# A change to a kernel

A Trainium2 kernel in raw Bass. Each change is traced through the code before it is run; then its result is given, and at the end why.

## The inputs

From the reference program:

~~~python
D_MODEL = 1024
BATCH = 1
SEQ = 256
DEPTH = 1
CHUNK = 64
ATT_HEADS = 8
HEAD_DIM = 64
ATT_WIDTH = ATT_HEADS * HEAD_DIM
LRU_WIDTH = D_MODEL - ATT_WIDTH
LRU_BLOCKS = 8
LRU_BLOCK_DIM = LRU_WIDTH // LRU_BLOCKS
CONV_WIDTH = 4
LRU_C = 8.0
Q_BLOCK = 128
N_GROUPS = 4
EXPERTS_PER_GROUP = 8
TOP_K_INNER = 2
D_EXPERT = 256
RMS_EPS = 1e-6
IN_SIZES = (ATT_WIDTH, ATT_WIDTH, ATT_WIDTH, ATT_HEADS, LRU_WIDTH, LRU_WIDTH)
IN_COLS = sum(IN_SIZES)
DEPTH_2 = 4
N_MIXERS = 3
D_FF = 2816
NORM_EPS = 1e-6
HALF_STEP = 0.5
ML_HEADS = 4
ML_DQK = D_MODEL // 8
ML_DV = D_MODEL // 4
ML_CHUNK = 64
ML_CONV = 4
ML_GATE_CAP = 15.0
ML_IN = 2 * ML_HEADS * ML_DQK + 2 * ML_HEADS * ML_DV + 2 * ML_HEADS
RW_HEAD = 64
RW_HEADS = D_MODEL // RW_HEAD
RW_LORA_W = 64
RW_LORA_A = 64
RW_LORA_G = 128
RW_LN_EPS = 64e-5
RT_HEADS = 4
RT_DK = D_MODEL // RT_HEADS
RT_DV = 2 * RT_DK
RT_CHUNK = 128
RT_ROPE_BASE = 10000.0
RT_IN = 2 * RT_HEADS * RT_DK + 2 * RT_HEADS * RT_DV
F32 = jnp.float32
def setup_inputs(seed=0):
    out = dict(first_inputs(seed))
    for name, value in second_inputs(seed + 1).items():
        if name != "x":
            out[name + "_2"] = value
    return out
def setup_inputs(seed=0):
    import zlib
    import numpy as np
    out = dict(_drawn_inputs(seed))
    spreads = {}
    factors = {'b_a': 8.0, 'b_x': 4.278, 'b_group': 2.821}
    for name, (base, spread) in spreads.items():
        noise = np.random.default_rng([zlib.crc32(name.encode()), seed]).standard_normal(out[name].shape)
        drawn = base * np.exp(spread * noise) if base else spread * noise
        out[name] = jnp.asarray(drawn.astype(out[name].dtype))
    for name, factor in factors.items():
        out[name] = (out[name] * factor).astype(out[name].dtype)
    return out
~~~

## The kernel

This version passes the check below. Parts that the changes do not touch are left out, as marked.

~~~python
from contextlib import ExitStack
import concourse.bass as bass
import numpy as np
from concourse import mybir
F32, F32R, I32 = mybir.dt.float32, mybir.dt.float32r, mybir.dt.int32
ACT, ALU = mybir.ActivationFunctionType, mybir.AluOpType
AX = mybir.AxisListType.X
P, T, D = 128, 256, 1024
KT, TT = D // P, T // P
RING, BANKS = 3, 4
PW = 256
EPS = 1e-6
# ... lines 13 to 22 left out
RW_HEADS, RW_N, RW_CHUNK = 16, 64, 64
# ... lines 24 to 74 left out
class Counts:
# ... lines 76 to 86 left out
        self.sums = 0
# ... lines 88 to 98 left out
    def crossed(self):
# ... lines 100 to 121 left out
def block_kernel(nc, d, out, consts, decays):
    ctx = ExitStack()
    with ctx:
        def sem(name):
            return ctx.enter_context(nc.semaphore(name))
# ... lines 127 to 179 left out
        bank_all, acc_all = (ctx.enter_context(nc.psum_tensor(f"{x}_all", [P, BANKS * 512], F32)) for x in ("bank", "acc"))
        bank, acc = ([x[:, i * 512:i * 512 + 512] for i in range(BANKS)] for x in (bank_all, acc_all))
# ... lines 182 to 198 left out
        turned = sem("turned")
# ... lines 200 to 226 left out
        def C(name, rows=P):
# ... lines 228 to 232 left out
        ident = C("ident")
# ... lines 234 to 242 left out
        def row_view(slot, rows=P, tiles=2):
# ... lines 244 to 293 left out
        def pe_wide_tok(pe, banks, slot, half):
            for t in range(TT):
                for k in range(KT // 2):
                    w, tok, x = slice(k * 2 * PW, k * 2 * PW + 2 * PW), slice(t * P, t * P + P), half * KT // 2 + k
# ... lines 298 to 303 left out
        def pe_narrow(pe, n, a, cols, tok, wait=None):
# ... lines 305 to 315 left out
        def pe_rows(pe, slot, k0, start, hi=mix_hi, lo=mix_lo):
            for k in range(2):
                for t in range(TT):
                    for half in range(2):
                        w, tok = slice(k * D + half * 512, k * D + half * 512 + 512), slice(t * P, t * P + P)
# ... lines 321 to 323 left out
        def pe_last_rows(pe, panels, ready, between=None):
            for t in range(TT):
                tok = slice(t * P, t * P + P)
# ... lines 327 to 347 left out
        def pe_project(pe, c, panels, columns, first=0, **more):
# ... lines 349 to 357 left out
        def act_high(act, c, t, scale, dst=act_hi):
            for j in range(KT // 2):
                act.wait_ge(turned, 8 * c.norms + 4 * t + j + 1)
# ... lines 361 to 368 left out
        def act_cross(act, c, g=None, dst=act_hi, low=True, late=True, home=None, deferred=False):
# ... lines 370 to 384 left out
            def spread(t):
                act.wait_ge(x_rstd, 2 * c.x_stats + t + 1)
                act.activation(diag[:, t, :], ident, ACT.Copy, scale=rstd[:, 2 + t:3 + t]).then_inc(diag_ready, 1)
# ... lines 388 to 436 left out
        def act_load(act, c, g):
            def spread(t):
                act.wait_ge(x_rstd, t + 1)
                act.activation(diag[:, t, :], ident, ACT.Copy, scale=rstd[:, 2 + t:3 + t]).then_inc(diag_ready, 1)
            def high(t):
                for j in range(KT // 2):
                    act.wait_ge(turned, 4 * t + max(j + 1, 4 * t * (j // 2)))
# ... lines 444 to 464 left out
        def dve_lower(dve, c, t, scale):
            for j in range(KT // 2):
                dve.wait_ge(norm_hi, 8 * c.norms + 4 * t + j + 1)
                for m in range(2):
                    k, tok = 2 * j + m, slice(t * P, t * P + P)
# ... lines 470 to 554 left out
        def dve_load(dve, c, g):
            def lower(t):
                for j in range(KT // 2):
                    dve.wait_ge(norm_hi, 4 * t + max(j + 1, 4 * t * (j // 2)))
                    for k in (2 * j, 2 * j + 1):
                        tok = slice(t * P, t * P + P)
# ... lines 561 to 616 left out
        def pe_turn(pe, c, t, low=True, quarter=None, n=None):
# ... lines 618 to 620 left out
            for k in range(KT):
# ... lines 622 to 634 left out
                if k % 2:
                    last.then_inc(turned, 1)
# ... lines 637 to 647 left out
            def wait(k):
                if k % 2 == 0:
                    pe.wait_ge(normed, 8 * (c.lows - 1) + 4 * t + k // 2 + 1)
            return wait
        def pe_half(pe, b, weights, t, wait=None, between=None):
            for k in range(KT):
# ... lines 654 to 657 left out
                w, tok = slice(k * PW, k * PW + PW), slice(t * P, t * P + P)
# ... lines 659 to 661 left out
        def pe_half_part(pe, b, weights, t, low):
            for k in range(KT):
                dst, w, tok = bank[b][:, t * PW:t * PW + PW], slice(k * PW, k * PW + PW), slice(t * P, t * P + P)
# ... lines 665 to 689 left out
        def pe_load(pe, c):
            p, n = c.p, c.n
            first, second = ((w_hi[:, q % RING, :], w_lo[:, q % RING, :]) for q in (p, p + 1))
            for t in range(TT):
                pe.wait_ge(diag_ready, t + 1)
                for k in range(KT):
                    last = pe.matmul(turn_place(c, t, k), X[:, t, k * P:k * P + P], diag[:, t, :], start=True, stop=True)
                    if k % 2:
                        last.then_inc(turned, 1)
# ... lines 699 to 943 left out
        for name, (first, rows) in VEC.items():
# ... lines 945 to 982 left out
        def pe_setup(pe):
# ... lines 984 to 990 left out
            pe.matmul(acc[3][:, 0:MIX_ROWS], rows_in[0:MIX_ROWS, 0, :], ident[0:MIX_ROWS, 0:MIX_ROWS], start=True,
# ... lines 992 to 997 left out
            def done(self, ins, key, rep=0):
                assert self.count == rep * self.size + self.at[key], (key, self.count)
                self.count += 1
                ins.then_inc(self.sem, 1)
            def wait(self, eng, key, rep=0):
                eng.wait_ge(self.sem, rep * self.size + self.at[key] + 1)
# ... lines 1004 to 1019 left out
        A_EV += [("turn", h) for h in range(4)] + [("scores", h) for h in range(4, 8)] + [("values", 0), ("values", 1)]
        A_EV += [("turn", 4), ("turn", 5), ("out", 0), ("values", 2), ("turn", 6), ("turn", 7), ("out", 1), ("values", 3)]
# ... lines 1022 to 1059 left out
        def pool_att(pool, c):
# ... lines 1061 to 1070 left out
            for odd, key in enumerate(("even", "odd")):
                rows = slice(0, ATT_HEADS) if odd else slice(64, 64 + ATT_HEADS)
                pick = ident[rows, (0 if odd else 64) + odd:(0 if odd else 64) + ATT_HEADS:2]
# ... lines 1074 to 1088 left out
        def pe_att(pe, c):
# ... lines 1090 to 1092 left out
            for j in range(VEC_TILES):
                last = pe.transpose(acc[0][:, j * P:j * P + P], rows_in[:, j, :], ident)
# ... lines 1095 to 1098 left out
            def done(last):
                last.then_inc(tensor_done, 1)
# ... lines 1101 to 1105 left out
            def scores(h):
# ... lines 1107 to 1113 left out
                for t, cols, at in ((1, T, 0), (0, P, T)):
                    pe.matmul(acc[h % 4][:, at:at + cols], qz[:, h, t * P:t * P + P], kz[:, h, 0:cols], start=True, stop=False)
                    last = pe.matmul(acc[h % 4][:, at + cols - P:at + cols], ident, C("neg_qk"), start=False, stop=True)
                done(last)
            def turn(h):
                b = result("turn", h)
                att_dve.wait(pe, ("probs", h))
                for j3, src in enumerate((T, 0, P)):
                    last = pe.transpose(b[:, j3 * P:j3 * P + P], probs[:, h % 4, src:src + P], ident)
                done(last)
            def values(pair):
                b = result("values", pair)
                for h2 in range(2):
                    head = 2 * pair + h2
                    wait_evacuated(pe, N["turn", head])
                    dst = b[64 * h2:64 * h2 + 64, :]
                    v = slice(64 * head, 64 * head + 64)
                    pe.matmul(dst[:, 0:T], v_tok[:, 0, v], probs_T[:, head % 4, 0:T], start=True, stop=False)
                    last = pe.matmul(dst[:, P:T], v_tok[:, 1, v], probs_T[:, head % 4, T:384], start=False, stop=True)
                done(last)
# ... lines 1134 to 1169 left out
            values(0)
            values(1)
# ... lines 1172 to 1174 left out
            values(2)
# ... lines 1176 to 1178 left out
            values(3)
            def ready(i):
                pe.wait_ge(lo_made, c.p + 13 + i)
                for pair in (2 * i, 2 * i + 1):
                    wait_evacuated(pe, N["values", pair])
            pe_last_rows(pe, [((c.p + 12 + i) % RING, mix_hi, mix_lo, 2 * i) for i in range(2)], ready)
            att_moved(c)
        def act_att(act, c):
# ... lines 1187 to 1229 left out
            def turned_copy(h):
                if h >= 4:
                    act.wait_ge(tensor_done, E["values", (h - 4) // 2])
                read(copy(probs_T[:, h % 4, :], got("turn", h)[:, 0:384]), "turn", h)
            def high(pair):
                att_act.done(copy(mix_hi[:, pair, :], got("values", pair)[:, 0:T]), ("high", pair))
# ... lines 1236 to 1297 left out
        def dve_att(dve, c):
# ... lines 1299 to 1338 left out
            def low(pair):
                att_act.wait(dve, ("high", pair))
                read(dve.tensor_tensor(mix_lo[:, pair, :], bank[N["values", pair] % BANKS][:, 0:T],
                                       mix_hi[:, pair, :].bitcast(F32), ALU.subtract), "values", pair)
# ... lines 1343 to 1442 left out
        HALF = P // 2
# ... lines 1444 to 1504 left out
        def pe_moe(pe, c):
            N, E = moe_places(c)
            parts, outs = moe_banks(c)
# ... lines 1508 to 1520 left out
            c.crossed()
# ... lines 1522 to 1525 left out
            def part(*key):
                return parts[MOE_USE[key] % 2]
# ... lines 1528 to 1534 left out
            def gather(r, half, b):
                cols = HALF if r == 3 else P
                pe.wait_ge(take_made, SPARSE.index(r) + 1)
# ... lines 1538 to 1555 left out
            for i, ranks in enumerate(((0, 1), (2,))):
                b = result("back", i)
                for j, r in enumerate(ranks):
                    for t in range(TT):
                        last = pe.transpose(b[:, j * T + t * P:j * T + t * P + P], moe_slot[:, r, t, :], ident)
                last.then_inc(tensor_done, 1)
            pe.wait_ge(router, 3)
            for j in range(4):
                b = result("share", j)
                for h in range(2):
                    e = 2 * j + h
                    for t in range(TT):
                        last = pe.matmul(b[:, h * T + t * P:h * T + t * P + P], combine[:, t, e:e + 1].to_broadcast([P, P]),
                                         ident, start=True, stop=True)
# ... lines 1570 to 1601 left out
            def turn(i):
                rows = HALF if EXEC[i][0] == 3 else P
                pe.wait_ge(product_ready, MOE_NTH[i])
                for m in range(2):
                    last = pe.transpose(part("G", i)[:, m * rows:m * rows + rows], gated[0:rows, i % 2, m * P:m * P + P],
                                        ident[0:rows, 0:rows])
# ... lines 1608 to 1611 left out
            def half_rows(i, half):
                r, e = EXEC[i]
                slot = MOE_PAN["D", i] % RING
                if half == 0:
                    rows_ready(i)
                    if e == 0:
                        s = SPARSE.index(r)
# ... lines 1619 to 1640 left out
            def scatter(s):
                r, last_one = SPARSE[s], s == 2
                for t in range(TT):
                    for half in range(2):
                        if t == 0:
                            pe.wait_ge(out_lo, 2 * s + half + 1)
                        to, cols = moe_back[:, r - 1, t * P:t * P + P], slice(half * 512, half * 512 + 512)
                        pe.matmul(acc[2 * t + half][:, :], to, moe_xhi[:, r - 1, cols], start=False, stop=False)
                        last = pe.matmul(acc[2 * t + half][:, :], to, moe_xlo[:, r - 1, cols], start=False, stop=last_one)
# ... lines 1650 to 1672 left out
        def act_moe(act, c):
# ... lines 1674 to 1676 left out
            parts, outs = moe_banks(c)
# ... lines 1678 to 1690 left out
            def part(*key):
                return parts[MOE_USE[key] % 2]
# ... lines 1693 to 1733 left out
            for i, (r, e) in enumerate(EXEC):
# ... lines 1735 to 1740 left out
                if i > 2:
                    ahead("D", i - 3)
                    if i - 3 in LAST_OF.values():
# ... lines 1744 to 1761 left out
        def dve_moe(dve, c):
# ... lines 1763 to 1766 left out
            parts, outs = moe_banks(c)
# ... lines 1768 to 1772 left out
            def first_of_max(dst, values, top_, width, rev, r):
                own(dve.tensor_tensor(dst, values, over(top_, TT, width), ALU.is_ge))
# ... lines 1775 to 1792 left out
            def part(*key):
                return parts[MOE_USE[key] % 2]
            def gather(r, half, b):
# ... lines 1796 to 1798 left out
                for j in range(4):
                    k = 4 * half + j
                    x = slice(k * P, k * P + cols)
                    to = moe_xhi[:, r - 1, k * P + HALF:k * P + P] if r == 3 else moe_xlo[:, r - 1, x]
                    last = dve.scalar_tensor_tensor(to, b[:, j * cols:j * cols + cols], vecs[:, g + k:g + k + 1],
# ... lines 1804 to 1904 left out
            def hidden_lo(i):
# ... lines 1906 to 1913 left out
                to = mix_hi[:, x, HALF:P] if r == 3 else mix_lo[:, x, 0:P]
                dve.tensor_tensor(to, part("G", i)[:, 0:2 * rows].rearrange("p (a b) -> p a b", a=2),
# ... lines 1916 to 1918 left out
            def outputs(i):
                r = EXEC[i][0]
                for half in range(2):
                    cols = slice(half * 512, half * 512 + 512)
                    dve.wait_ge(out_hi, 2 * SPARSE.index(r) + half + 1)
                    dve.tensor_tensor(moe_xlo[:, r - 1, cols], outs[half][:, :], moe_xhi[:, r - 1, cols].bitcast(F32),
                                      ALU.subtract).then_inc(out_lo, 1)
            for i in range(EXPERTS):
# ... lines 1927 to 1929 left out
                if i > 2:
                    ahead("D", i - 3)
                    if i - 3 in LAST_OF.values():
# ... lines 1933 to 1953 left out
        def final_crossed(c):
            c.crossed()
# ... lines 1956 to 2012 left out
        def dve_final(dve, c):
# ... lines 2014 to 2024 left out
            def scaled(t):
                dve.wait_ge(x_rstd, 2 * c.x_stats + t + 1)
                dve.wait_ge(x_summed_act, 2 * c.x_stats + t + 1)
                dve.wait_ge(turned, 8 * c.norms + 4 * t + 4)
# ... lines 2029 to 2129 left out
        def pe_ml(pe, c, r):
# ... lines 2131 to 2135 left out
            def done(last):
                last.then_inc(tensor_done, 1)
# ... lines 2138 to 2146 left out
            def decays(h):
                b = acc[h]
                for at, cols in ((0, T), (T, P)):
                    pe.matmul(b[:, at:at + cols], ident[:, h:h + 1].to_broadcast([P, P]), ml_nM[:, T - cols:T],
                              start=True, stop=False)
                    last = pe.matmul(b[:, at:at + P], ident, C("neg_st"), start=False, stop=True)
# ... lines 2153 to 2168 left out
            for t in range(TT):
                last = pe.matmul(b[0:4, t * P:t * P + P], ml_g[:, t, :], ident, start=True, stop=True)
# ... lines 2171 to 2174 left out
            for t in range(TT):
                last = pe.matmul(b[:, 4 * t:4 * t + 4], ml_nM[:, t * P:t * P + P], ident[:, 0:4], start=True, stop=True)
# ... lines 2177 to 2215 left out
            for j in range(4):
# ... lines 2217 to 2221 left out
                for m in range(2):
                    for t in range(TT):
                        k = 2 * j + m
                        last = pe.transpose(b[:, m * T + t * P:m * T + t * P + P], scratch[:, t, k * P:k * P + P], ident)
# ... lines 2226 to 2449 left out
        rt_dve = Steps("rt_dve", ["angle", "swapped"] + [f"rot{j}" for j in range(8)] + [f"S{h}" for h in range(4)]
# ... lines 2451 to 2483 left out
        def pe_rt(pe, c):
# ... lines 2485 to 2489 left out
            def done(last):
                last.then_inc(tensor_done, 1)
# ... lines 2492 to 2518 left out
            def turn(h):
                rt_dve.wait(pe, f"scaled{h}")
                for i in range(2):
                    b = result("turn", h, i)
                    for m in range(2):
                        for t in range(TT):
                            at = h % 2 * RT_DV + (2 * i + m) * P
                            last = pe.transpose(b[:, m * T + t * P:m * T + t * P + P], scratch[:, t, at:at + P], ident)
# ... lines 2527 to 2626 left out
        def dve_rt(dve, c):
# ... lines 2628 to 2650 left out
            def swapped():
                rt_act.wait(dve, "sin")
                own(dve.tensor_copy(rt_sc[:, 0, :], rt_cs[:, 1, :]))
                rt_dve.done(dve.tensor_copy(rt_sc[:, 1, :], rt_cs[:, 0, :]), "swapped")
                rt_dve.wait(dve, "swapped")
# ... lines 2656 to 2704 left out
            swapped()
# ... lines 2706 to 2750 left out
        L, CHUNKS = RW_CHUNK, T // RW_CHUNK
        (rw_s0,) = layout("rw_low", ("s0", [P, 8, T]), at=scratch_at)
        (rw_g,) = layout("rw_gate", ("g", [P, 8, T]), at=scratch_at + 8192)
        rw_hxr, rw_k, rw_v, rw_a, rw_w, rw_tmp, rw_end, rw_norm, rw_mean, rw_var, rw_ka = layout(
            "rw", ("hxr", [P, 3, 8, T]), ("k", [P, 8, T]), ("v", [P, 8, T]),
            ("a", [P, 8, T]), ("w", [P, 8, T]), ("tmp", [P, 2, 512]), ("end", [P, 8, CHUNKS]), ("norm", [P, TT, 16]),
            ("mean", [P, CHUNKS, 8]), ("var", [P, CHUNKS, 8]), ("ka", [P, 8]))
        rw_lora_hi = nc.alloc_sbuf_tensor_at("rw_lora_hi", [P, 3, T], F32R, offset=work0 + 7 * 8192)
        rw_lora_lo = nc.alloc_sbuf_tensor_at("rw_lora_lo", [P, 3, T], F32R, offset=gain_at)
        rw_h, rw_xx, rw_r = (rw_hxr[:, j, :, :] for j in range(3))
        rw_lora = rw_w[:, 0:3, :]
        rw_bonus, rw_ak, rw_rb, rw_rk = layout("rwm", ("bonus", [P, 8, T]), ("ak", [P, CHUNKS, 512]),
                                               ("rb", [P, 8, T]), ("rk", [P, 8, T]), at=act_at)
        (rw_S,) = layout("rws", ("S", [P, 2, 512]), at=gain_at)
        chunked = lambda a: a[:, :, :].rearrange("p (c x) t -> p c (x t)", c=CHUNKS)
# ... lines 2766 to 2778 left out
        RW_EV += [(x, ch) for ch in range(CHUNKS) for x in ("A", "V2", "K", "B2", "K2")]
        for l in range(1, 6):
            RW_EV += [(x, ch, l) for x in "ZU" for ch in range(CHUNKS)]
        for ch in range(CHUNKS):
# ... lines 2783 to 2787 left out
        RW_RES = {k: j for j, k in enumerate(k for k in RW_EV if k[0] not in ("A", "K", "rhs", "S", "Z"))}
        rw_L = [rw_tmp[:, 0, :], rw_tmp[:, 1, :], rw_S[:, 0, :], rw_S[:, 1, :]]
        RW_PAIR = {"A": slice(0, 2 * 512), "K": slice(2 * 512, 4 * 512)}
        def rw_pair(x, i):
            return acc_all[:, RW_PAIR[x]].rearrange("p (k i s) -> p k i s", i=2, s=RW_N)[:, :, i, :]
        RW_PARTS = {ch: [(ch,)] if ch < 3 else [(3, 0), (3, 1)] for ch in range(CHUNKS)}
        RW_DVE = ["xx"] + [("kprime", j) for j in range(4)] + ["kk", "b+", "a-", "prod", "tilde", "bonus"] + [(x, ch) for ch in range(CHUNKS) for x in ("A", "K", "Y0")]
        for l in range(1, 5):
            RW_DVE += [("Y", ch, l) for ch in range(CHUNKS)]
        for ch in range(CHUNKS):
            RW_DVE += [("low", ch - 3)] * (ch >= 3)
            RW_DVE += [("centre", ch - 1), ("var", ch - 1)] * (ch >= 1)
            RW_DVE += [("out", 1), ("low", 1), ("scale", 2)] if ch == 3 else [("S", ch, 0), ("S", ch, 1)]
            RW_DVE += [("scale", ch - 1)] * (1 <= ch < 3) + [("out", 0)] * (ch == 2)
        RW_DVE += [("centre", 3, 0), ("centre", 3, 1), ("var", 3, 0), ("var", 3, 1), ("out", 2)]
        RW_DVE += [("scale", 3, 0), ("scale", 3, 1), ("low", 2), ("out", 3, 0), ("low", 3, 0), ("out", 3, 1), ("low", 3, 1)]
        rw_dve = Steps("rw_dve", RW_DVE)
        RW_ACT = [("m", j) for j in range(4)] + ["e+", "end", "e-", "fill"] + [("Z", ch, l) for l in range(1, 6) for ch in range(CHUNKS)]
        for ch in range(CHUNKS):
# ... lines 2807 to 2812 stand in the diff
        def rw_moved(c):
            c.p += 14; c.n += len(RW_RES); c.e += len(RW_EV)
        def rw_set(x):
            return (mix_hi, mix_lo) if RW_MIXES.index(x) % 2 else (act_hi, act_lo)
        def rw_mix(x):
            return rw_a if x in "ka" else rw_s0
        def rw_cols(part):
            return (0, 8) if len(part) == 1 else (4 * part[1], 4 * part[1] + 4)
        def sp_rw(sp, c):
            w = d["rw_w_rkv_2"][0].rearrange("i (k p) c -> i p k c", p=P)
            def project(x, i):
                for j in range(4):
                    p = c.p + RW_PAN[x] + j
                    sp_panel(sp, p, p % RING, [(col_view(p % RING), w[i, :, :, j * PW:j * PW + PW])])
            project("k", 1)
            p = c.p + RW_PAN["l1"]
            v = col_view(p % RING)
            sp.wait_ge(lo_made, p - (RING - 1))
            sp.dma_start(v[:, :, 64:128], d["rw_a1_2"][0].rearrange("(k p) c -> p k c", p=P)).then_inc(rw_extra, 16)
# ... lines 2832 to 2845 left out
        def pe_rw(pe, c):
            pe_cross(pe, c, low=False)
            N, E = rw_places(c)
            def B(*key):
                pe_result_free(pe, N[key])
                return bank[N[key] % BANKS]
            def done(last):
                last.then_inc(tensor_done, 1)
            def mix_ready(x):
                i = RW_MIXES.index(x)
                def wait(k):
                    if k % 2 == 0:
                        pe.wait_ge(rw_mlow, 4 * i + k // 2 + 1)
                return wait
            def project(x, panels=range(4)):
                hi, lo = rw_set(x)
                for j in panels:
                    p = c.p + RW_PAN[x] + j
                    pe.wait_ge(lo_made, p + 1)
                    B(x, j)
# ... lines 2866 to 2869 left out
            for x in "wag":
                b = B("l1", x)
# ... lines 2872 to 2879 left out
            b = B("sum")
# ... lines 2881 to 2889 left out
            for i, x in enumerate("wag"):
                pe.wait_ge(rw_lora_low, i + 1)
                for j in range(4):
                    b = B("l2", x, j)
# ... lines 2894 to 2899 left out
            rw_pool.wait(pe, "norm")
            for j in range(4):
                b = B("norm", j)
                for m in range(2):
                    for t in range(TT):
                        k = 2 * j + m
                        for par in range(2):
                            last = pe.matmul(b[64 * par:64 * par + 64, m * T + t * P:m * T + t * P + P],
                                             rw_norm[:, t, 2 * k + par:2 * k + par + 1].to_broadcast([P, RW_N]), ident,
                                             start=True, stop=True)
                done(last)
            project("r", range(1, 4))
            project("v")
            rw_dve.wait(pe, "prod")
            for j in range(4):
                b = B("bonus", j)
                done(pe.matmul(b[:, :], C("head_ones"), rw_s0[:, 2 * j:2 * j + 2, :].rearrange("p a t -> p (a t)"),
                               start=True, stop=True))
            def each(k0=0, k1=8):
# ... lines 2919 to 2939 stand in the diff
                    if l == 1:
                        rw_dve.wait(pe, ("A", 3) if ch < 2 else ("K", 3))
                    rw_dve.wait(pe, ("Y", ch, l - 1) if l > 1 else ("Y0", ch))
                    for k, rows in each():
                        last = pe.matmul(acc[ch][rows, k * L:k * L + L], rw_L[ch][rows, k * L:k * L + L], rw_xx[rows, k, tok],
                                         start=True, stop=True)
                    done(last)
                for ch in range(CHUNKS):
                    b = B("U", ch, l)
                    rw_act.wait(pe, ("Z", ch, l))
                    for k, rows in each():
# ... lines 2951 to 2962 stand in the diff
                return lambda rows, k: a[rows, k, ch * L:ch * L + L]
            def small(a):
                return lambda rows, k: a[rows, k * L:k * L + L]
            def state(ch):
                return lambda rows, k: rw_S[rows, ch % 2, k * L:k * L + L]
            def turn(*part):
                b = B("turn", *part)
                rw_dve.wait(pe, ("scale", *part))
                k0, k1 = rw_cols(part)
                for k, rows in each(k0, k1):
                    last = pe.matmul(b[rows, k * L:k * L + L], rw_Y[rows, part[0], k * L:k * L + L], ident[rows, rows],
                                     start=True, stop=True)
                done(last)
# ... lines 2976 to 2988 stand in the diff
                    rw_act.wait(pe, ("rhs", ch, half))
                    for k, rows in each(4 * half, 4 * half + 4):
                        last = pe.matmul(b[rows, k % 4 * L:k % 4 * L + L], rw_inv[rows, ch, k * L:k * L + L],
                                         rw_rhs[rows, k * L:k * L + L], start=True, stop=True)
                    done(last)
                if ch >= 2:
# ... lines 2995 to 3006 stand in the diff
                    done(last)
# ... lines 3008 to 3014 stand in the diff
                rw_dve.wait(pe, ("low", 3, j // 2) if t else ("low", 1))
                for half in halves:
                    for k in range(2):
                        w = slice(k * D + half * 512, k * D + half * 512 + 512)
                        w_high, w_low = (w_hi[:, p % RING, w], w_lo[:, p % RING, w]) if j < 3 else (a[:, w] for a in home_of(RW_HOME))
                        last = split_product(pe, acc[2 * t + half][:, :], mix_hi[:, 2 * j + k, tok], mix_lo[:, 2 * j + k, tok],
                                             w_high, w_low, j == t and k == 0, j == 3 and k == 1)
                    if j == 3:
                        last.then_inc(tensor_done if t == half == 1 else acc_done, 1)
                return last
            rw_act.wait(pe, ("rhs", 3, 1))
            out_rows(0, 0)
            turn(2)
            out_rows(1, 0)
            turn(3, 0)
            turn(3, 1)
            out_rows(2, 0)
            done(out_rows(1, 1))
            done(out_rows(0, 1))
# ... lines 3034 to 3041 left out
        def act_rw(act, c):
# ... lines 3043 to 3051 left out
            def high(x, quarters=range(4)):
                i = RW_MIXES.index(x)
# ... lines 3054 to 3072 left out
            def k_copies(j):
                b = got("k", j)
                act.activation(rw_k[:, 2 * j:2 * j + 2, :], b[:, :].rearrange("p (m t) -> p m t", m=2), ACT.Copy)
                for m in range(2):
                    k = 2 * j + m
                    act.activation(rw_v[:, k, :], b[:, m * T:m * T + T], ACT.Copy, scale=V("k_k", k))
# ... lines 3079 to 3087 left out
            def blend(j):
                if j >= 2:
                    rw_dve.wait(act, ("kprime", j - 2))
# ... lines 3091 to 3093 left out
                for m in range(2):
                    k = 2 * j + m
                    last = act.activation(rw_tmp[:, j % 2, m * T:m * T + T], rw_a[:, k, :], ACT.Identity, scale=V("k_a", k),
# ... lines 3097 to 3124 left out
            second("a", rw_a, "a0")
# ... lines 3126 to 3137 left out
            rw_dve.wait(act, "xx")
# ... lines 3139 to 3141 left out
            rw_act.done(act.activation(rw_end[:, :, :], rw_w[:, :, L - 1::L], ACT.Exp, scale=-KAPPA), "end")
# ... lines 3143 to 3148 left out
            rw_dve.wait(act, "kk")
            for j in range(4):
                b = got("v", j)
                read(act.activation(rw_v[:, 2 * j:2 * j + 2, :], b[:, :].rearrange("p (m t) -> p m t", m=2), ACT.Copy),
                     "v", j)
                ahead(13 + j, E["v", j])
            rw_dve.wait(act, "tilde")
            diagonal = C("ident2").unsqueeze(1).to_broadcast([P, 8 * CHUNKS, L])
            rw_act.done(act.activation(rw_inv[:, :, :].rearrange("p c (k s) -> p (c k) s", s=L), diagonal, ACT.Copy), "fill")
            rw_dve.wait(act, "bonus")
            for ch in range(CHUNKS):
                for x, dst in (("V2", rw_v), ("B2", rw_a), ("K2", rw_k)):
                    b = got(x, ch)
                    read(act.activation(dst[:, :, ch * L:ch * L + L], b[:, :].rearrange("p (k s) -> p k s", s=L), ACT.Copy),
                         x, ch)
            for l in range(1, 6):
                for ch in range(CHUNKS):
                    act.wait_ge(tensor_done, E["Z", ch, l])
                    rw_act.done(act.activation(rw_Z[:, ch, :], acc[ch][:, :], ACT.Copy), ("Z", ch, l))
            def square(*part):
                k0, k1 = rw_cols(part)
                cols = slice(k0 * L, k1 * L)
                rw_dve.wait(act, ("centre", *part))
                rw_act.done(act.activation(rw_Z[:, part[0], cols], rw_Y[:, part[0], cols], ACT.Square), ("square", *part))
            def high_out(*part):
                k0, k1 = rw_cols(part)
                rw_dve.wait(act, ("out", *part))
                rw_act.done(act.activation(mix_hi[:, k0:k1, part[0] * L:part[0] * L + L],
                                           rw_Y[:, part[0], k0 * L:k1 * L].rearrange("p (k s) -> p k s", s=L), ACT.Copy),
                            ("high", *part))
            for ch in range(CHUNKS):
# ... lines 3180 to 3207 left out
        def dve_rw(dve, c):
# ... lines 3209 to 3216 left out
            def mixed(x, k, tok):
                return dve.scalar_tensor_tensor(rw_mix(x)[:, k, tok], rw_xx[:, k, tok], V("mu", 8 * RW_MU[x] + k),
                                                rw_h[:, k, tok], ALU.mult, ALU.add)
            def mix(x):
                i, reuse = RW_MIXES.index(x), {"a": "k", "g": "w", "r": "g", "v": "r"}
                for q in range(4):
                    if x in reuse:
                        dve.wait_ge(rw_mlow, 4 * RW_MIXES.index(reuse[x]) + q + 1)
# ... lines 3225 to 3227 left out
            def low(x, quarters=range(4)):
                hi, lo = rw_set(x)
                for q in quarters:
                    two = slice(2 * q, 2 * q + 2)
                    dve.wait_ge(rw_mhi, 4 * RW_MIXES.index(x) + q + 1)
# ... lines 3233 to 3276 left out
            rw_dve.done(last, "xx")
# ... lines 3278 to 3281 left out
            for j in range(4):
                two = slice(2 * j, 2 * j + 2)
                rw_act.wait(dve, ("m", j))
                rw_dve.done(dve.tensor_tensor(rw_k[:, two, :], rw_k[:, two, :],
                                              rw_tmp[:, j % 2, :].rearrange("p (m t) -> p m t", m=2), ALU.mult), ("kprime", j))
            dve.wait_ge(rw_mixed, 24)
            for j in range(4):
                b = got("norm", j)
                two = slice(2 * j, 2 * j + 2)
                last = dve.tensor_tensor(rw_h[:, two, :], rw_v[:, two, :], b[:, :].rearrange("p (m t) -> p m t", m=2),
# ... lines 3292 to 3295 left out
            rw_dve.done(dve.tensor_tensor(rw_a[:, :, :], rw_a[:, :, :], rw_h[:, :, :], ALU.mult), "kk")
# ... lines 3297 to 3299 left out
            rw_dve.wait(dve, "kk")
            rw_dve.done(dve.tensor_tensor(rw_a[:, :, :], rw_a[:, :, :], rw_xx[:, :, :], ALU.mult), "b+")
            ahead(10)
            rw_act.wait(dve, "e-")
            kk, e = (a[:, :, :].rearrange("p k (c s) -> p k c s", s=L) for a in (rw_h, rw_w))
            for k in range(KT):
                dve.tensor_scalar(kk[:, k, :, 0:1], kk[:, k, :, 0:1], -1.0, None, ALU.mult)
                last = dve.scalar_tensor_tensor(kk[:, k, :, 1:L], kk[:, k, :, 1:L], -1.0, e[:, k, :, 0:L - 1],
                                                ALU.mult, ALU.mult)
            rw_dve.done(last, "a-")
            ahead(11)
            dve.wait_ge(rw_mlow, 24)
            for j in range(4):
                wait_evacuated(dve, N["r", j])
                for k in (2 * j, 2 * j + 1):
                    last = dve.scalar_tensor_tensor(rw_s0[:, k, :], rw_r[:, k, :], V("r_k", k), rw_k[:, k, :],
                                                    ALU.mult, ALU.mult)
            rw_dve.done(last, "prod")
            ahead(12)
            ahead(13)
            rw_dve.wait(dve, "prod")
            dve.tensor_tensor(rw_k[:, :, :], rw_k[:, :, :], rw_xx[:, :, :], ALU.mult)
            rw_dve.done(dve.tensor_tensor(rw_r[:, :, :], rw_r[:, :, :], rw_w[:, :, :], ALU.mult), "tilde")
            ahead(14)
            ahead(15)
            for j in range(4):
# ... lines 3326 to 3330 left out
                last = dve.tensor_tensor(rw_bonus[:, two, :], b[:, :].rearrange("p (m t) -> p m t", m=2), rw_v[:, two, :],
# ... lines 3332 to 3334 left out
            rw_dve.done(dve.nop(), "bonus")
            rw_dve.wait(dve, "tilde")
            def mask(name):
                return C(name).unsqueeze(1).to_broadcast([P, 8, L])
            def eight(a):
                return a.rearrange("p (k s) -> p k s", s=L)
            def turned_inverse(ch):
                return dve.transpose(rw_xx[:, :, ch * L:ch * L + L], eight(rw_inv[:, ch, :]))
# ... lines 3343 to 3350 left out
            for ch in range(CHUNKS):
                tok = slice(ch * L, ch * L + L)
                dve.wait_ge(tensor_done, E["A", ch])
                dve.copy_predicated(eight(rw_inv[:, ch, :]), mask("level0").bitcast(I32), rw_pair("A", 0))
                dve.tensor_tensor(eight(rw_L[ch]), rw_pair("A", 0), mask("strict"), ALU.mult)
                rw_dve.done(dve.tensor_tensor(rw_rb[:, :, tok], rw_pair("A", 1), mask("incl"), ALU.mult), ("A", ch))
                dve.wait_ge(tensor_done, E["K", ch])
                dve.tensor_tensor(eight(rw_ak[:, ch, :]), rw_pair("K", 0), mask("strict"), ALU.mult)
                rw_dve.done(dve.tensor_tensor(rw_rk[:, :, tok], rw_pair("K", 1), mask("incl"), ALU.mult), ("K", ch))
                rw_dve.wait(dve, ("A", ch))
                rw_dve.done(turned_inverse(ch), ("Y0", ch))
            for l in range(1, 6):
                for ch in range(CHUNKS):
                    b = got("U", ch, l)
                    read(dve.copy_predicated(eight(rw_inv[:, ch, :]), mask(f"level{l}").bitcast(I32), eight(b[:, :])), "U", ch, l)
                    if l < 5:
                        wait_evacuated(dve, N["U", ch, l])
                        rw_dve.done(turned_inverse(ch), ("Y", ch, l))
# ... lines 3369 to 3372 left out
            def centre(*part):
                k0, k1 = rw_cols(part)
                ch = part[0]
                y = eight(rw_Y[:, ch, k0 * L:k1 * L])
# ... lines 3377 to 3381 left out
                rw_dve.done(dve.scalar_tensor_tensor(y, spread(mean, k1 - k0), -1.0 / RW_N, y, ALU.mult, ALU.add),
                            ("centre", *part))
            def var(*part):
                k0, k1 = rw_cols(part)
                rw_act.wait(dve, ("square", *part))
                rw_dve.done(dve.tensor_reduce(rw_var[:, part[0], k0:k1], eight(rw_Z[:, part[0], k0 * L:k1 * L]), AX, ALU.add),
                            ("var", *part))
            def scale(*part):
                k0, k1 = rw_cols(part)
                y = eight(rw_Y[:, part[0], k0 * L:k1 * L])
                rw_pool.wait(dve, ("rstd", *part))
                rw_dve.done(dve.tensor_tensor(y, y, spread(rw_var[:, part[0], k0:k1], k1 - k0), ALU.mult), ("scale", *part))
            def out(*part):
                k0, k1 = rw_cols(part)
                ch = part[0]
                tok = slice(ch * L, ch * L + L)
                y = eight(rw_Y[:, ch, k0 * L:k1 * L])
                b = got("turn", *part)
                rw_pool.wait(dve, "bonus")
                read(dve.tensor_tensor(y, eight(b[:, k0 * L:k1 * L]), rw_g[:, k0:k1, tok], ALU.mult), "turn", *part)
                wait_evacuated(dve, N[("turn", *part)])
                rw_dve.done(dve.tensor_tensor(y, y, rw_bonus[:, k0:k1, tok], ALU.add), ("out", *part))
            def low_out(*part):
                k0, k1 = rw_cols(part)
                rw_act.wait(dve, ("high", *part))
                rw_dve.done(dve.tensor_tensor(mix_lo[:, k0:k1, part[0] * L:part[0] * L + L], eight(rw_Y[:, part[0], k0 * L:k1 * L]),
                                              mix_hi[:, k0:k1, part[0] * L:part[0] * L + L].bitcast(F32), ALU.subtract), ("low", *part))
            def state(ch, half):
# ... lines 3410 to 3418 left out
                rw_dve.done(last, ("S", ch, half))
            for ch in range(CHUNKS):
# ... lines 3421 to 3454 left out
        def pool_rw(pool, c):
# ... lines 3456 to 3464 left out
            rw_dve.wait(pool, "bonus")
# ... lines 3466 to 3475 left out
            for ch in range(CHUNKS):
                for part in RW_PARTS[ch]:
                    k0, k1 = rw_cols(part)
                    v = rw_var[:, ch, k0:k1]
                    rw_dve.wait(pool, ("var", *part))
# ... lines 3481 to 3493 left out
        at = 0
# ... lines 3495 to 3575 left out
~~~

## The check

Each version is built for the chip and then run in the instruction-level simulator with its race detector on. The run must end, and the outputs must be finite and agree with the reference within bounds. A version can fail by a data race, a semaphore race, a deadlock, NaN or inf, wrong values, a read of memory that it has not written, or a refusal by the build. The simulator fills memory that was never written with NaN and refuses most reads of bytes that still belong to an earlier tile.

## Change 1, to the kernel above

~~~diff
--- before.py
+++ after.py
@@ -2807,6 +2807,7 @@
             RW_ACT += [("rhs", ch, 0), ("rhs", ch, 1)] + [("square", ch - 1)] * (ch >= 1) + [("high", ch - 2)] * (ch >= 2)
         RW_ACT += [("square", 3, 0), ("square", 3, 1), ("high", 2), ("high", 3, 0), ("high", 3, 1)]
         rw_act = Steps("rw_act", RW_ACT)
+        rw_crossed = sem("rw_crossed")
         rw_pool = Steps("rw_pool", ["ka", "norm", "bonus"] + [("rstd", *p) for ch in range(CHUNKS) for p in RW_PARTS[ch]])
         def rw_places(c):
             return {k: c.n + j for k, j in RW_RES.items()}, {k: c.e + j for k, j in RW_DONE.items()}
@@ -2919,21 +2920,25 @@
                 for k in range(k0, k1):
                     for par in range(2):
                         yield k, slice(64 * par, 64 * par + 64)
+            def swapped(rows):
+                return slice(64 - rows.start, 128 - rows.start)
             rw_dve.wait(pe, "tilde")
             for ch in range(CHUNKS):
                 tok = slice(ch * L, ch * L + L)
-                for x, left in (("A", rw_a), ("V2", rw_v), ("K", rw_k), ("B2", rw_a), ("K2", rw_k)):
-                    if x in RW_PAIR:
-                        if ch:
-                            rw_dve.wait(pe, (x, ch - 1))
-                        for k, rows in each():
-                            out = acc_all[rows, RW_PAIR[x]].rearrange("p (k i s) -> p k i s", i=2, s=L)
-                            last = pe.matmul(out[:, k, :, :], left[rows, k, tok], rw_hxr[rows, 0:3:2, k, tok], start=True, stop=True)
-                    else:
-                        b = B(x, ch)
-                        for k, rows in each():
-                            last = pe.matmul(b[rows, k * L:k * L + L], left[rows, k, tok], ident[rows, rows], start=True, stop=True)
-                    done(last)
+                for x, left, y, turned in (("A", rw_a, "V2", rw_v), ("K", rw_k, "B2", rw_a), (None, None, "K2", rw_k)):
+                    if x and ch:
+                        rw_dve.wait(pe, (x, ch - 1))
+                    b = B(y, ch)
+                    for k, rows in each():
+                        if x:
+                            to = rows if x == "A" else swapped(rows)
+                            out = acc_all[to, RW_PAIR[x]].rearrange("p (k i s) -> p k i s", i=2, s=L)
+                            last_x = pe.matmul(out[:, k, :, :], left[rows, k, tok], rw_hxr[rows, 0:3:2, k, tok], start=True, stop=True)
+                        to = rows if y == "B2" else swapped(rows)
+                        last_y = pe.matmul(b[to, k * L:k * L + L], turned[rows, k, tok], ident[rows, rows], start=True, stop=True)
+                    if x:
+                        done(last_x)
+                    done(last_y)
             for l in range(1, 6):
                 for ch in range(CHUNKS):
                     tok = slice(ch * L, ch * L + L)
@@ -2951,12 +2956,19 @@
                         at = (rows, ch, slice(k * L, k * L + L))
                         last = pe.matmul(b[rows, k * L:k * L + L], rw_Z[at], rw_inv[at], start=True, stop=True)
                     done(last)
-            def parts(half, b, left, right, start, stop):
+            def parts(half, b, left, right, start, stop, crossed=False):
                 for k, rows in each(4 * half, 4 * half + 4):
-                    at = slice(k % 4 * L, k % 4 * L + L)
-                    last = pe.matmul(b[rows, at], left(rows, k), right(rows, k), start=start and k == 4 * half,
+                    at, of = slice(k % 4 * L, k % 4 * L + L), swapped(rows) if crossed else rows
+                    last = pe.matmul(b[rows, at], left(of, k), right(of, k), start=start and k == 4 * half,
                                      stop=stop and k == 4 * half + 3)
                 return last
+            from_v = [(x, ch, half) for ch in range(CHUNKS)
+                      for x in (("k", "rk", "ak") if ch < 3 else ("rk",)) for half in range(2)]
+            def values(x, ch, half, b, left, at):
+                last = parts(half, b, left, chunk_of(rw_v, at), True, False, True)
+                last.then_inc(rw_crossed, 1)
+            def values_in(x, ch, half):
+                pe.wait_ge(rw_crossed, from_v.index((x, ch, half)) + 1)
             def local(a, ch):
                 return lambda rows, k: a[rows, ch, k * L:k * L + L]
             def chunk_of(a, ch):
@@ -2976,13 +2988,14 @@
             for ch in range(CHUNKS):
                 for half in range(2):
                     if ch == 0:
-                        done(parts(half, acc[half], local(rw_ak, 0), chunk_of(rw_v, 0), True, True))
+                        done(parts(half, acc[half], local(rw_ak, 0), chunk_of(rw_v, 0), True, True, True))
                     else:
                         rw_dve.wait(pe, ("S", ch - 1, half))
+                        values_in("ak", ch - 1, half)
                         done(parts(half, acc[half], chunk_of(rw_h, ch), state(ch), False, True))
                 if ch < 3:
                     for half in range(2):
-                        parts(half, acc[2 + half], chunk_of(rw_k, ch), chunk_of(rw_v, ch), True, False)
+                        values("k", ch, half, acc[2 + half], chunk_of(rw_k, ch), ch)
                 for half in range(2):
                     b = B("u", ch, half)
                     wait_evacuated(pe, N["U", ch, 5])
@@ -2995,12 +3008,14 @@
                     turn(ch - 2)
                 y = [B("y", ch, half) for half in range(2)]
                 for half in range(2):
-                    parts(half, y[half], chunk_of(rw_rk, ch), chunk_of(rw_v, ch), True, False)
+                    values("rk", ch, half, y[half], chunk_of(rw_rk, ch), ch)
                 for half in range(2):
                     wait_evacuated(pe, N["u", ch, half])
                     if ch < 3:
+                        values_in("k", ch, half)
                         done(parts(half, acc[2 + half], chunk_of(rw_a, ch), small(rw_u), False, True))
                 for half in range(2):
+                    values_in("rk", ch, half)
                     last = parts(half, y[half], chunk_of(rw_rb, ch), small(rw_u), False, ch == 0)
                     if ch:
                         last = parts(half, y[half], chunk_of(rw_r, ch), state(ch), False, True)
@@ -3008,7 +3023,7 @@
                 if ch < 3:
                     for half in range(2):
                         rw_act.wait(pe, ("rhs", ch, half))
-                        parts(half, acc[half], local(rw_ak, ch + 1), chunk_of(rw_v, ch + 1), True, False)
+                        values("ak", ch, half, acc[half], local(rw_ak, ch + 1), ch + 1)
             def out_rows(j, t, halves=(0, 1)):
                 p, tok = c.p + RW_PAN["out"] + j, slice(t * P, t * P + P)
                 pe.wait_ge(lo_made, p + 1)
~~~

### Trace

1. Hunks in order.
   - (a) New semaphore `rw_crossed`.
   - (b) The A/V2/K/B2/K2 loop is merged into pairs (A,V2), (K,B2), (none,K2). V2, K and K2 now write the opposite 64 partitions through `swapped(rows)`. It touches `acc_all`, the rotating `bank`s and `tensor_done`.
   - (c) `parts` gains `crossed`, which takes both operands from the opposite half. `from_v`, `values` and `values_in` count `rw_crossed`.
   - (d) The first `ak` product of chunk 0 is crossed. `ak` and `k` go through `values`, in acc[0..1] and acc[2..3].
   - (e) `rk` goes through `values` into the y banks, with waits before the products that add to them.
   - (f) The next chunk's `ak` goes through `values`.

2. Names. `for x, left, y, turned in` makes `turned` local to `pe_rw` and hides the semaphore. Would some line of `pe_rw` want the semaphore? `pe_cross(pe, c, low=False)` is another function and takes the outer name. The printed part of `pe_rw` has no other use. `y` is a string only inside the loop and is rebound by `y = [B("y", ch, half) ...]` before its later reads. `last_x` is read only under `if x`. `swapped(slice(0,64))` is slice(64,128), and `swapped(slice(64,128))` is slice(0,64).

3. Operand legality in the merged loop. `left[rows, k, tok]` and `rw_hxr[rows, 0:3:2, k, tok]` both start at `rows.start`. The output starts at `to.start`, 0 or 64. That is a 64-row, 64-column tile at (0,0), (0,64), (64,0) or (64,64). The Trainium skill's TensorE page takes the row position from the operands and the column position from the output, at multiples of 32, and lets the two compose. Output size is 2*64 = 128 columns per k. For k=3 it spans columns 384..511, and for k=4 columns 512..639, so each stays in one bank. Closed.

4. Completion count. `RW_EV += [(x, ch) ... for x in ("A", "V2", "K", "B2", "K2")]`. The new loop calls done(last_x), done(last_y) as A,V2, then K,B2, then K2, which is the same order and five increments per chunk. The last A matmul is issued just before the last V2 matmul, and the TensorE page says matmuls complete in program order. The counts agree.

5. Does taking `B(y, ch)` before the A matmuls make a cycle? Results go V2,B2,K2 per chunk over four banks. Relative to V2 of chunk 0: V2 of chunk 2 is number 6 and needs number 2 (K2 of chunk 0); B2 of chunk 2 needs number 3 (V2 of chunk 1). Those are freed by ACT, whose loop waits only on tensor results already issued. Chunk 0's first results wait on banks of the "bonus" matmuls, which DVE reads before `rw_dve.done(dve.nop(), "bonus")`, ahead of its wait for A. For A of chunk 1, `rw_dve.wait(pe, ("A", 0))` needs only A of chunk 0; K of chunk 1 likewise needs K of chunk 0. No cycle.

6. In-place overwrites by ACT. V2 overwrites `rw_v` for that chunk after E[V2], when all V2 reads have completed. B2 overwrites `rw_a` after E[B2]; A and B2, the readers of `rw_a`, are earlier. K2 overwrites `rw_k` after E[K2]; K and K2 are earlier. The bonus read of `rw_v` is covered by `rw_dve.wait(act, "bonus")`.

7. PSUM within the merged loop. Bank of V2: par 0 uses tile (0,64), par 1 tile (64,0). Each quadrant sees a single row tile for all eight k. A uses (0,0) and (64,64); K uses (0,64) and (64,0); B2 uses (0,0) and (64,64). The PSUM page flags different row tiles in one bank × quadrant; different column tiles on disjoint partitions are allowed. Across chunks the banks go through `B`, and acc through the A or K wait.

8. Where does each head's data sit? Head half `rows`: A, B2, inverse, Z, u, S, h, r and rb are natural. V2, K (giving `rw_ak`, `rw_rk`) and K2 are opposite.
   - `ak` x v: both read at `of`, output at `rows`: the same head, natural.
   - `rk` x v: the same. `k` x v: K2 and V2 both opposite, output natural.
   - `rw_a` x u, `rw_rb` x u, `rw_h` x S and `rw_r` x S: uncrossed and all natural.
   Every printed product reading `rw_v`, `rw_k`, `rw_ak` or `rw_rk` after the turns has crossed=True, chunk 0's `done(parts(..., True, True, True))` included. Could the masks differ between halves? `mask("strict")` and `mask("incl")` serve heads of both halves in the same way, since one K block covers even and odd heads. A mask that suited only one half would have given one parity of heads wrong values already. Swapping a parity needs the same pattern. Their defining lines are left out, and the use is symmetric.

9. Accumulation flags. `start and k == 4 * half` fires once for par 0 and once for par 1. Each clears bank × its own two quadrants, because the output is still b[rows]. For k=5..7 the columns are clear and are overwritten. The uncrossed follow-up has start False and adds to set bits. The zero regions match.

10. Crossed then uncrossed into one quadrant is two row tiles, the collision on the PSUM page. Order of increments: chunk 0 gives k0,k1 (1,2), rk0,rk1 (3,4), ak0,ak1 (5,6); chunk 1 gives 7..12; chunk 2 gives 13..18; chunk 3 gives rk 19,20. `from_v` lists k, rk, ak per chunk with half inside, and only rk for 3: 20 entries in the code's order.
    - Chunk 0: `values_in("k",0,0)` waits 1 before `rw_a` x u; `values_in("rk",0,0)` waits 3 before `rw_rb` x u.
    - Chunk 1: `values_in("ak",0,0)` waits 5, half 1 waits 6.
    - Chunk 2: ak of chunk 1 waits 11,12; k waits 13,14; rk waits 15,16.
    - Chunk 3: ak of chunk 2 waits 17,18; rk waits 19,20.
    The increment sits on the last matmul, and completion is in program order, so both quadrants are covered. Every waited value was issued earlier on the same queue, so no hang. Only PE increments it, in one order.

11. The reverse direction, uncrossed then crossed.
    - acc[half] before chunk 0: the last writes are Z of level 5, copied by ACT; `rw_act.wait(pe, ("Z", ch, l))` for all four chunks precedes. acc[2+half] for k of chunk 0: same wait.
    - acc[2+half] for k of chunk 1: the previous `rw_a` x u was consumed for S(0,half). `rw_dve.wait(pe, ("S", ch - 1, half))` for both halves stands before the `values("k", ...)` loop.
    - acc[half] for ak: `rw_act.wait(pe, ("rhs", ch, half))` stands directly before it.
    - y banks: `B("y", ch, half)` waits for the bank's previous result to be evacuated.
    - Z level 1 after K: waits ("A",3) or ("K",3). Closed in each place.

12. Data readiness for crossed products. `rw_v`, `rw_k` written by ACT precede its Z copies, which PE awaits. `rw_ak`, `rw_rk` are ordered by ("K",3) on DVE. Tail: `out_rows(0, 0)` follows ("rhs",3,1), so acc[0..1] is read out, and acc[2..3] was last used for S(2), awaited in chunk 3. `turn` writes banks through `B`.

13. Repetition. `rw_crossed` is never reset, so a second run of `pe_rw` would pass its waits early. `rw_dve` and `rw_act` are used with rep 0 and weights `[0]`, and `Steps.done` would assert on a second pass. One run only. The semaphore total is in omitted lines; one more is small growth.

14. Weighing. No fault was found. The riskiest access is the uncrossed accumulation onto a crossed partial sum in one bank × quadrant, closed by `pe.wait_ge(rw_crossed, from_v.index((x, ch, half)) + 1)`. The remaining doubt is whether the builder accepts the off-diagonal 64x64 tiles, which the TensorE page allows. The forecast is a pass.

Verdict before the run: it passes the check (chance of passing: 85 in 100).

### Result

The version passed the check. It also gave the right result on a Trainium2 chip.

## Why change 1 passed

A near version failed with a data race:

~~~text
PsumBankConflict: PSUM bank conflict (core 0): PE WRITE(bank_all) and the earlier PE WRITE(bank_all) both use PSUM bank 1, partitions 0-31, and nothing orders them: the earlier instruction is PE instruction #8782 and engine PE is only synchronized with PE instructions through #8775. PSUM collision: two Tensor Engine matmuls from different row tiles (stationary operands at SBUF partitions 64 and 0, tiling mode 64x64) write the same PSUM bank quadrant (partitions 0-63 and 0-63) without ordering. The PE array runs different row tiles of one tiling mode concurrently; on trn2 this is NRT error 1004 (PSUM_COLLISION) at 4 or more fp32 columns per matmul and silently wrong sums at 1-2 columns.
[cut]
~~~

From that version to this one:

~~~diff
--- before.py
+++ after.py
@@ -2808,4 +2808,5 @@
         RW_ACT += [("square", 3, 0), ("square", 3, 1), ("high", 2), ("high", 3, 0), ("high", 3, 1)]
         rw_act = Steps("rw_act", RW_ACT)
+        rw_crossed = sem("rw_crossed")
         rw_pool = Steps("rw_pool", ["ka", "norm", "bonus"] + [("rstd", *p) for ch in range(CHUNKS) for p in RW_PARTS[ch]])
         def rw_places(c):
@@ -2962,4 +2963,11 @@
                                      stop=stop and k == 4 * half + 3)
                 return last
+            from_v = [(x, ch, half) for ch in range(CHUNKS)
+                      for x in (("k", "rk", "ak") if ch < 3 else ("rk",)) for half in range(2)]
+            def values(x, ch, half, b, left, at):
+                last = parts(half, b, left, chunk_of(rw_v, at), True, False, True)
+                last.then_inc(rw_crossed, 1)
+            def values_in(x, ch, half):
+                pe.wait_ge(rw_crossed, from_v.index((x, ch, half)) + 1)
             def local(a, ch):
                 return lambda rows, k: a[rows, ch, k * L:k * L + L]
@@ -2984,8 +2992,9 @@
                     else:
                         rw_dve.wait(pe, ("S", ch - 1, half))
+                        values_in("ak", ch - 1, half)
                         done(parts(half, acc[half], chunk_of(rw_h, ch), state(ch), False, True))
                 if ch < 3:
                     for half in range(2):
-                        parts(half, acc[2 + half], chunk_of(rw_k, ch), chunk_of(rw_v, ch), True, False, True)
+                        values("k", ch, half, acc[2 + half], chunk_of(rw_k, ch), ch)
                 for half in range(2):
                     b = B("u", ch, half)
@@ -3000,10 +3009,12 @@
                 y = [B("y", ch, half) for half in range(2)]
                 for half in range(2):
-                    parts(half, y[half], chunk_of(rw_rk, ch), chunk_of(rw_v, ch), True, False, True)
+                    values("rk", ch, half, y[half], chunk_of(rw_rk, ch), ch)
                 for half in range(2):
                     wait_evacuated(pe, N["u", ch, half])
                     if ch < 3:
+                        values_in("k", ch, half)
                         done(parts(half, acc[2 + half], chunk_of(rw_a, ch), small(rw_u), False, True))
                 for half in range(2):
+                    values_in("rk", ch, half)
                     last = parts(half, y[half], chunk_of(rw_rb, ch), small(rw_u), False, ch == 0)
                     if ch:
@@ -3013,5 +3024,5 @@
                     for half in range(2):
                         rw_act.wait(pe, ("rhs", ch, half))
-                        parts(half, acc[half], local(rw_ak, ch + 1), chunk_of(rw_v, ch + 1), True, False, True)
+                        values("ak", ch, half, acc[half], local(rw_ak, ch + 1), ch + 1)
             def out_rows(j, t, halves=(0, 1)):
                 p, tok = c.p + RW_PAN["out"] + j, slice(t * P, t * P + P)
~~~

The weakest place is an uncrossed product added to a crossed one in the same bank. For output partitions 0-63, `values("rk", ...)` reads its operands at partitions 64-127, row tile 64. Then `chunk_of(rw_rb, ch), small(rw_u)` reads partitions 0-63, row tile 0. Both are PE instructions, and the PSUM page says two row tiles of one tiling mode in one bank × quadrant collide, so queue order is not enough.

The near version issued the same pair with no wait. Its message names `bank_all`, bank 1, partitions 0-31, stationary operands at 64 and 0: likely this y pair, since the crossed `k` and `ak` products write `acc`. `wait_evacuated(pe, N["u", ch, half])` does not help there, because `u` is issued before `rk`.

The passing version puts `last.then_inc(rw_crossed, 1)` on the last crossed matmul and waits in `values_in("rk", ch, half)`, 3 and 4 in chunk 0. PE completes matmuls in program order, so that increment covers both partition halves. `values_in("ak", ...)` guards the `acc` pair likewise. For `k`, the printed `u` evacuation wait likely gives the order already, since `u` is issued after `k`; a version without only that wait was not run.

The deciding rule stands in the message and on the PSUM page.

The trace in hindsight. The forecast was right. Step 10 decided it: it named crossed-then-uncrossed row tiles in one quadrant and traced the waits. Recounted, `from_v` has 3 × 6 + 2 = 20 entries in issue order, and the chunk 2 waits are 11,12 for ak, 13,14 for k and 15,16 for rk. Step 8 (mask definitions), step 5 (the reads that free the banks) and step 12 (the readers of acc) rested partly on left-out lines. The build and the chip result settle step 14's doubt about the off-diagonal 64x64 tiles.

To carry over. When a change makes some matmuls read the other 64 partitions, list every later matmul into the same PSUM bank and quadrant from the other row tile, and check that a PE wait on a completion increment of the earlier one stands between them.
